# A change to a kernel

A Trainium2 kernel in raw Bass. Each change is traced through the code before it is run; then its result is given, and at the end why.

## The inputs

From the reference program:

~~~python
D_MODEL = 1024
BATCH = 1
SEQ = 512
DEPTH = 1
CHUNK = 64
N_FOX_HEADS = 8
N_SB_HEADS = 8
HEAD_DIM = D_MODEL // (N_FOX_HEADS + N_SB_HEADS)
FOX_WIDTH = N_FOX_HEADS * HEAD_DIM
SB_WIDTH = N_SB_HEADS * HEAD_DIM
MIX_WIDTH = FOX_WIDTH + SB_WIDTH
PROJ_DIM = 3 * FOX_WIDTH + N_FOX_HEADS + 3 * SB_WIDTH
Q_BLOCK = 128
N_EXPERTS = 32
TOP_K = 4
D_FF = D_MODEL
SWIGLU_LIMIT = 7.0
SWIGLU_ALPHA = 1.702
MOE_BLOCK = 128
RMS_EPS = 1e-5
kernel_name = "hymba_fox_stickbreaking_moe_block"
_drawn_inputs = setup_inputs
def setup_inputs(seed: int = 0) -> dict:
    key = jax.random.key(seed)
    ks = jax.random.split(key, 16)
    nrm = jax.random.normal
    L = DEPTH
    x = nrm(ks[0], (BATCH, SEQ, D_MODEL), jnp.float32)
    norm1_g = 1.0 + 0.02 * nrm(ks[1], (L, D_MODEL), jnp.float32)
    w_in = nrm(ks[2], (L, D_MODEL, PROJ_DIM), jnp.float32) * D_MODEL ** -0.5
    b_f = jnp.linspace(1.0, 5.0, N_FOX_HEADS, dtype=jnp.float32)[None, :] + 0.1 * nrm(ks[3], (L, N_FOX_HEADS), jnp.float32)
    g_fox = 1.0 + 0.02 * nrm(ks[4], (L, FOX_WIDTH), jnp.float32)
    g_sb = 1.0 + 0.02 * nrm(ks[5], (L, SB_WIDTH), jnp.float32)
    w_out = nrm(ks[6], (L, MIX_WIDTH, D_MODEL), jnp.float32) * MIX_WIDTH ** -0.5
    norm2_g = 1.0 + 0.02 * nrm(ks[7], (L, D_MODEL), jnp.float32)
    w_router = nrm(ks[8], (L, D_MODEL, N_EXPERTS), jnp.float32) * D_MODEL ** -0.5
    b_router = 0.01 * nrm(ks[9], (L, N_EXPERTS), jnp.float32)
    w1 = nrm(ks[10], (L, N_EXPERTS, D_MODEL, 2 * D_FF), jnp.float32) * D_MODEL ** -0.5
    b1 = 0.01 * nrm(ks[11], (L, N_EXPERTS, 2 * D_FF), jnp.float32)
    w2 = nrm(ks[12], (L, N_EXPERTS, D_FF, D_MODEL), jnp.float32) * D_FF ** -0.5
    b2 = 0.01 * nrm(ks[13], (L, N_EXPERTS, D_MODEL), jnp.float32)
    norm_f_g = 1.0 + 0.02 * nrm(ks[14], (D_MODEL,), jnp.float32)
    return {"x": x, "norm1_g": norm1_g, "w_in": w_in, "b_f": b_f, "g_fox": g_fox,
            "g_sb": g_sb, "w_out": w_out, "norm2_g": norm2_g, "w_router": w_router,
            "b_router": b_router, "w1": w1, "b1": b1, "w2": w2, "b2": b2,
            "norm_f_g": norm_f_g}
def setup_inputs(seed=0):
    import zlib
    import numpy as np
    out = dict(_drawn_inputs(seed))
    spreads = {}
    factors = {'b1': 8.0, 'b2': 8.0, 'norm_f_g': 2.876}
    for name, (base, spread) in spreads.items():
        noise = np.random.default_rng([zlib.crc32(name.encode()), seed]).standard_normal(out[name].shape)
        drawn = base * np.exp(spread * noise) if base else spread * noise
        out[name] = __import__('jax').numpy.asarray(drawn.astype(out[name].dtype))
    for name, factor in factors.items():
        out[name] = (out[name] * factor).astype(out[name].dtype)
    return out
~~~

## The kernel

This version passes the check below. Parts that the changes do not touch are left out, as marked.

~~~python
import concourse.bass as bass
from concourse import mybir
from contextlib import ExitStack
F32 = mybir.dt.float32
F32R = mybir.dt.float32r
BF16 = mybir.dt.bfloat16
I32 = mybir.dt.int32
U32 = mybir.dt.uint32
ACT = mybir.ActivationFunctionType
ALU = mybir.AluOpType
AX = mybir.AxisListType
P = 128
D = 1024
KT = D // P
S = 512
TT = S // P
# ... lines 17 to 19 left out
E = 32
TOPK = 4
EPS = 1e-5
LIMIT = 7.0
ALPHA = 1.702
MASKED = -1e30
BANK = 512
SLOT = 2048
SLOTS = 12
PIECE = 1024
STAGES = 4
# ... lines 31 to 34 left out
ITEMS = E + OVER
# ... lines 36 to 38 left out
W_IN_PIECES, W_OUT_PIECES = TILES, KT
MOE0 = W_IN_PIECES + W_OUT_PIECES
OPROJ_PIECES = W_OUT_PIECES
W1P, W2P = 2 * KT, KT
# ... lines 43 to 76 left out
def build(nc, x, norm1_g, w_in, b_f, g_fox, g_sb, w_out, norm2_g, w_router, b_router, w1, b1, w2, b2,
# ... lines 78 to 82 left out
    with ExitStack() as ctx:
        def sb(name, shape, dt=F32):
            return ctx.enter_context(nc.sbuf_tensor(name, shape, dt))
        def sem(name):
            return ctx.enter_context(nc.semaphore(name))
        tn_d = nc.dram_tensor("tn_scratch", (S, D), F32, kind="Internal").ap()
        x2_d = nc.dram_tensor("x2_scratch", (S, D), F32, kind="Internal").ap()
        ring = sb("ring", [P, SLOTS * SLOT])
        ring_at = nc.sbuf_base - 4 * SLOTS * SLOT
        stage_hi = sb("stage_hi", [P, STAGES, PIECE], F32R)
# ... lines 93 to 95 left out
        qk = sb("qk", [P, 16, S])
        qk_at = nc.sbuf_base - 4 * 16 * S
        room = sb("room", [P, 2560])
        room_at = nc.sbuf_base - 4 * 2560
        identF = sb("identF", [P, P])
# ... lines 101 to 106 left out
        before = sb("before", [P, P], BF16)
# ... lines 108 to 112 left out
        wtab = sb("wtab", [P, ITEMS])
        seltab = sb("seltab", [P, ITEMS])
# ... lines 115 to 119 left out
        def over(name, shape, dt, at):
            return nc.alloc_sbuf_tensor_at(name, shape, dt, offset=at)[:]
        def in_slot(name, shape, dt, z, first=0):
            return over(name, shape, dt, ring_at + 4 * (z * SLOT + first))
# ... lines 124 to 129 left out
        aT_hi = act_hi[:, D:2 * D].rearrange("p (k s) -> p k s", k=KT)
        aT_lo = act_lo[:, D:2 * D].rearrange("p (k s) -> p k s", k=KT)
        def slot(z):
            return ring[:, z * SLOT:(z + 1) * SLOT]
# ... lines 134 to 158 left out
        v_lo = over("v_lo", [P, 2, TT, P], F32R, qk_at + 20480)
        vT = over("vT", [P, S], F32, qk_at + 24576)
        c_all = over("c_all", [P, S], F32R, qk_at + 26624)
        sel8 = over("sel8", [P, NH, P], F32R, qk_at + 28672)
        pbuf = over("pbuf", [P, 2, 2, BANK], F32, room_at)
        tri_raw = over("tri_raw", [P, P], F32, room_at)
# ... lines 165 to 173 stand in the diff
        x2 = [ring[:, 10 * SLOT + t * D:10 * SLOT + (t + 1) * D] for t in range(TT)]
        tn = [qk2[:, i, :] for i in (0, 1, 4, 5)]
        tT = [slot(6 + h).rearrange("p (k t) -> p k t", k=4) for h in range(2)]
        ohslot = over("ohslot", [P, 16, P], F32R, qk_at + 16 * S)
        over_slot = over("over_slot", [P, 16, P], F32R, qk_at + 32 * S)
        pay_at = qk_at + 48 * S + 4 * 1208
        pays = [over("pay01", [P, 8, 3, E], F32R, pay_at), in_slot("pay2", [P, 4, 3, E], F32R, 8, 1632),
                over("pay3", [P, 4, 3, E], F32R, pay_at)]
        over_pay = over("over_pay", [P, 16, 3, WIDE], F32R, pay_at)
# ... lines 183 to 191 stand in the diff
        glu = qk2[:, 1, :]
        lin = qk2[:, 2, :]
        sig = qk2[:, 3, :]
        yout = qk2[:, 4, :]
        gfb = qk2[:, 5, :]
        rt = qk[:, 12:16, :].rearrange("p a t -> p (a t)")
        sq_out = qk2[:, 3, :]
        def part(o, n):
            return rt[:, o:o + n]
        oh = part(0, 512).rearrange("p (a e) -> p a e", e=E)
        lg = part(512, 128)
        w4 = part(640, 16)
# ... lines 204 to 210 left out
        jm = part(788, 16)
        oba_k = part(804, 16)
        nov = part(820, 32)
        incl = part(852, 32)
        oba = part(884, 32)
        w_lo = part(916, 16)
# ... lines 217 to 222 stand in the diff
        obank = bank[6:8]
        fbank = [bank[i] for i in (0, 1, 4, 5, 2, 3, 6, 7)]
        pos_bank = [fbank[1], fbank[5], fbank[7]]
        ss1, rs1, r1 = cols[:, 0:4], cols[:, 4:8], cols[:, 8:12]
# ... lines 227 to 242 left out
        full = [sem(f"slot{z}_full") for z in range(SLOTS)]
        x_in = [sem(f"x_in{t}") for t in range(TT)]
        g1_in, vec_in, wrt_in = sem("g1_in"), sem("vec_in"), sem("wrt_in")
        g2_in, bias_in, gf_in = sem("g2_in"), sem("bias_in"), sem("gf_in")
        consts = sem("consts")
        split_hi, split_lo = sem("split_hi"), sem("split_lo")
        used = sem("pieces_used")
        h_sq, h_rs, h_norm, h_turned, h_hi, h_lo = (sem(n) for n in ("h_sq", "h_rs", "h_norm", "h_turned", "h_hi", "h_lo"))
        proj_hi, proj_lo, vt_copied, v_turned = (sem(n) for n in ("proj_hi", "proj_lo", "vt_copied", "v_turned"))
        f_split, f_mm, f_steps, c_split = sem("f_split"), sem("f_mm"), sem("f_steps"), sem("c_split")
        scored, neg_ready, p_ready, ps_ready = sem("scored"), sem("neg_ready"), sem("p_ready"), sem("ps_ready")
        pt_turned, pt_hi_r, pt_lo_r, pvf_done = sem("pt_turned"), sem("pt_hi_ready"), sem("pt_lo_ready"), sem("pvf_done")
        absz, e_ready, ln_ready, sp_raw, sp_ready = (sem(n) for n in ("absz", "e_ready", "ln_ready", "sp_raw", "sp_ready"))
        loga_ready, a_ready, av_hi_r, av_lo_r, pvs_done = (sem(n) for n in ("loga_ready", "a_ready", "av_hi_ready", "av_lo_ready", "pvs_done"))
        mix_hi, mix_sq, mix_lo, sq_added = sem("mix_hi"), sem("mix_sq"), sem("mix_lo"), sem("sq_added")
        tri_ready = sem("tri_ready")
        ssm_done, oproj, x2_add = sem("ssm_done"), sem("oproj"), sem("x2_add")
        sq_summed = sem("sq_summed")
        rsm_ready, ms_read = sem("rsm_ready"), sem("ms_read")
        x2_in, x2_sq, x2_rs, tn_ready = [sem(f"x2_in{h}") for h in range(2)], sem("x2_sq"), sem("x2_rs"), sem("tn_ready")
        r2_ready = sem("r2_ready")
        x2_out, tn_out = sem("x2_out"), sem("tn_out")
        x2_turned, tT_copied, logits_done, x2_gained = (sem(n) for n in ("x2_turned", "tT_copied", "logits_done", "x2_gained"))
        wrg_ready, lg_mm = sem("wrg_ready"), sem("lg_mm")
        exp_in, exp_out, onehots, pos_mm, counted = (sem(n) for n in ("exp_in", "exp_out", "onehots", "pos_mm", "counted"))
        w_ready, pay_ready, slots_ready, tab_mm, tables, wt_copied = (sem(n) for n in ("w_ready", "pay_ready", "slots_ready", "tab_mm", "tables", "wt_copied"))
# ... lines 269 to 277 stand in the diff
        fin_sq, fin_rs, fin_ready, out_done = (sem(n) for n in ("fin_sq", "fin_rs", "fin_ready", "out_done"))
        fin_in = [sem(f"fin_in{t}") for t in range(TT)]
        steps = {n: sem(n + "_steps") for n in ("pool", "dve")}
        count = {n: 0 for n in steps}
# ... lines 282 to 284 left out
        def link(eng, name, ins):
            count[name] += 1
            ins.then_inc(steps[name], 1)
# ... lines 288 to 290 left out
        def piece_ap(g):
            raw = slot(w_slot(piece_load(g)))
            if g < TILES:
                half = g // 3 % 2
# ... lines 295 to 304 left out
        class Run:
# ... lines 306 to 309 left out
            def split(self, r, j):
                return r * SPLIT + (self.split0 - W2P + j + 1)
# ... lines 312 to 323 left out
        def _(sp):
# ... lines 325 to 342 left out
            def load_w1(e, k, z):
                sp.dma_start(slot(z), w1_d[e, k]).then_inc(full[z], 16)
            for t in range(TT):
                if t % 2 == 0:
                    sp.wait_ge(split_lo, W_IN_PIECES + 2 + t)
                sp.dma_start(x2[t], x_d[t * P:(t + 1) * P, :]).then_inc(x2_in[t // 2], 16)
            sp.wait_ge(split_lo, W_IN_PIECES + 6)
            sp.dma_start(wrt, w_router_d.rearrange("(k p) e -> p k e", p=P)).then_inc(wrt_in, 16)
            sp.dma_start(brb, b_router[0:1, :].partition_broadcast(P)).then_inc(wrt_in, 16)
            sp.dma_start(g2b, norm2_g[0:1, :].partition_broadcast(P)).then_inc(g2_in, 16)
# ... lines 353 to 359 stand in the diff
            sp.wait_ge(ssm_done, 2)
            load_w1(0, 3, moe_slot(3))
            def load_body(e_w1, e_w2, c, waits):
                z = (c + 8) % SLOTS
                if waits is not None:
                    sp.wait_ge(*waits)
                if c < KT:
                    src = w1_d[e_w1, c] if isinstance(e_w1, int) else \
                        w1_d[bass.ds(e_w1, 1), c].rearrange("e p n -> p (e n)")
                    sp.dma_start(slot(z), src).then_inc(full[z], 16)
                else:
                    k = 2 * (c - KT)
                    src = w2_d[e_w2, k:k + 2].rearrange("k p n -> p k n") if isinstance(e_w2, int) else \
                        w2_d[bass.ds(e_w2, 1), k:k + 2].rearrange("e k p n -> p (e k) n")
                    sp.dma_start(slot(z).rearrange("p (k n) -> p k n", k=2), src).then_inc(full[z], 16)
# ... lines 375 to 381 stand in the diff
            sp.wait_ge(logits_done, 1)
            sp.wait_ge(gathered, 16)
            for c in (6, 7):
# ... lines 385 to 394 stand in the diff
            with sp.Fori(2, E) as t:
                for c in range(SLOTS):
                    load_body(t, t - 1, c, MAIN.freed(t - 1, c))
            for c in range(KT, SLOTS):
# ... lines 399 to 406 left out
            with sp.If(n_over > 0):
# ... lines 408 to 411 left out
                for c in range(KT):
                    z = moe_slot(c)
                    sp.wait_ge(*MAIN.freed(E - 1, c + 4))
                    sp.dma_start(slot(z), w1_d[bass.ds(e0, 1), c].rearrange("e p n -> p (e n)")).then_inc(full[z], 16)
# ... lines 416 to 430 left out
            for t in range(TT):
                sp.dma_start(total(t), x2_d[t * P:(t + 1) * P, :]).then_inc(fin_in[t], 16)
# ... lines 433 to 436 left out
            sp.wait_ge(tn_out, 16 * TT)
        @block.gpsimd
        def _(pool):
# ... lines 440 to 449 left out
            def constant(ins):
                made[0] += 1
                ins.then_inc(consts, 1)
# ... lines 453 to 500 left out
            def scatter(i):
# ... lines 502 to 506 left out
                nc.gpsimd.indirect_dma_start(out=x2_d[:, :], out_offset=bass.IndirectOffsetOnAxis(ap=sidx[:, 0:1], axis=0),
                                             in_=yout, in_offset=None, bounds_check=bound, oob_is_err=False,
                                             compute_op=ALU.add).then_inc(scattered, 16)
                pool.wait_ge(scattered, i * 16 + 16)
                pool.sem_inc(yout_free, 1)
            def gained(t):
                pool.wait_ge(x2_add, 2 * TT + 2 * t + 2)
                nc.gpsimd.tensor_tensor(tn[t], x2[t], g2b, ALU.mult).then_inc(x2_gained, 1)
            def payload(g):
# ... lines 516 to 520 left out
                for c, values in enumerate((row1, w_hi.bitcast(F32), w_lo)):
                    ins = nc.gpsimd.tensor_tensor(pays[g][:, :, c, :], oh[:, a:a + n], values[:, a:a + n].unsqueeze(2).to_broadcast([P, n, E]), ALU.mult)
                ins.then_inc(pay_ready, 1)
# ... lines 524 to 528 left out
            gained(3)
            payload(1)
            payload(2)
            pool.wait_ge(tn_out, 16 * TT)
            nc.gpsimd.memset(gath, 0.0).then_inc(gath_zero, 1)
# ... lines 534 to 541 stand in the diff
            def summed(x):
                for n in (16, 8, 4, 2, 1):
                    step(nc.gpsimd.tensor_tensor(x[:, :, 0:n], x[:, :, 0:n], x[:, :, n:2 * n], ALU.add))
            step(nc.gpsimd.tensor_tensor(over_oba, oh, oba.unsqueeze(1).to_broadcast([P, 16, E]), ALU.mult))
            summed(over_oba)
            step(nc.gpsimd.tensor_tensor(oba_k, over_oba[:, :, 0], jm, ALU.add))
# ... lines 548 to 553 left out
            pool.wait_ge(x2_out, 16 * TT)
# ... lines 555 to 572 left out
        def _(act):
            def hi(dst, src, wait_full, wait_used):
                if wait_full is not None:
                    act.wait_ge(*wait_full)
                if wait_used is not None:
                    act.wait_ge(used, wait_used)
                nc.scalar.copy(dst, src).then_inc(split_hi, 1)
# ... lines 580 to 585 left out
            def h_scale(t):
# ... lines 587 to 589 left out
                nc.scalar.activation(rs1[:, t:t + 1], ss1[:, t:t + 1], ACT.Ln, scale=1.0 / D, bias=epsc).then_inc(h_sq, 1)
# ... lines 591 to 608 left out
            def proj_evac(tile):
                p, r = divmod(tile, 3)
                b = bank[4 + (tile + (tile >= F_AT)) % 2]
                act.wait_ge(used, tile + 1)
                if r == 2:
                    if p:
                        act.wait_ge(v_turned, p)
                    nc.scalar.copy(vT[:], b).then_inc(vt_copied, 1)
# ... lines 617 to 621 left out
            def v_evac(p):
# ... lines 623 to 626 left out
                nc.scalar.copy(v_hi[:, p % 2], b.rearrange("p (t d) -> p t d", t=TT)).then_inc(proj_hi, 1)
# ... lines 628 to 648 left out
            def fox_exp(s):
# ... lines 650 to 656 left out
                for m in range(2):
                    ins = nc.scalar.activation(pbuf[:, b, m, 0:n], zpair[b][:, m, 0:n], ACT.Exp,
                                               bias=negmax[:, 2 * b + m:2 * b + m + 1],
                                               accum_out=rsum[:, 2 * b + m:2 * b + m + 1])
                ins.then_inc(p_ready, 1)
# ... lines 662 to 670 left out
            def mix_evac(kind, c):
                hi_t = stick_hi if kind else fox_hi
                act.wait_ge(*((pvs_done, TT * (c + 1)) if kind else (pvf_done, c + 1)))
                for m in range(2):
                    half = slice(64 * m, 64 * m + 64)
                    nc.scalar.activation(hi_t[half, c, :], obank[m][half, :], ACT.Copy,
                                         scale=gmix[half, 4 * kind + c:4 * kind + c + 1]).then_inc(mix_hi, 1)
# ... lines 678 to 681 left out
                for m in range(2):
                    half = slice(64 * m, 64 * m + 64)
                    dst = sq_new if c else sq_sum[kind]
                    nc.scalar.activation(dst[half, :], obank[m][half, :], ACT.Square).then_inc(mix_sq, 1)
# ... lines 686 to 696 left out
            nc.scalar.copy(wf_hi[:].rearrange("p k (g c) -> p k g c", g=4)[:, :, :, 0:NH],
                           wfraw[:].unsqueeze(2).to_broadcast([P, KT, 4, NH])).then_inc(f_split, 1)
# ... lines 699 to 709 left out
            for s in range(STEPS + 1):
# ... lines 711 to 726 left out
                    forget_gate()
                if s == STICK + 3:
                    scale_of_norm(1)
                if TT < s < STICK + TT and s % TT == 1:
# ... lines 731 to 739 stand in the diff
            def squares_of(t):
                act.wait_ge(x2_add, 2 * TT + 2 * t + 2)
                nc.scalar.activation(sq_out, x2[t], ACT.Square, accum_out=ss2[:, t:t + 1]).then_inc(x2_sq, 1)
            def root(t):
                act.wait_ge(x2_sq, t + 1)
                nc.scalar.activation(rs2[:, t:t + 1], ss2[:, t:t + 1], ACT.Ln, scale=1.0 / D, bias=epsc).then_inc(x2_rs, 1)
                act.wait_ge(x2_rs, t + 1)
                nc.scalar.activation(r2[:, t:t + 1], rs2[:, t:t + 1], ACT.Exp, scale=-0.5).then_inc(r2_ready, 1)
            def normal(t):
                act.wait_ge(x2_gained, t + 1)
# ... lines 750 to 768 left out
            squares_of(3)
            turned(6)
            turned(7)
            root(3)
# ... lines 773 to 781 stand in the diff
                   (full[z], turns) if h == 0 else None, used_at)
            def x_evac(t):
                act.wait_ge(x_turned, t + 1)
                nc.scalar.copy(xT_hi[:, 0:4, :], bank[6][:].rearrange("p (k t) -> p k t", k=4)).then_inc(xT_hi_r, 1)
                nc.scalar.copy(xT_hi[:, 4:8, :], bank[7][:].rearrange("p (k t) -> p k t", k=4)).then_inc(xT_hi_r, 1)
            def a_evac(t):
                act.wait_ge(a_turned, t + 1)
                for h in range(2):
                    nc.scalar.copy(aT_hi[:, 4 * h:4 * h + 4, :], bank[6 + h][:].rearrange("p (k t) -> p k t", k=4)).then_inc(aT_hi_r, 1)
            def gate(t):
                act.wait_ge(clipped, 2 * t + 1)
                wait(act, act_made, t)
                nc.scalar.activation(sig, glu, ACT.Gelu_apprx_sigmoid).then_inc(sig_done, 1)
            def y_evac(t, used_at):
                act.wait_ge(used, used_at)
                act.wait_ge(yout_free, t + 1)
                act.wait_ge(weight_ready, t + 1)
                for h in range(2):
                    ins = nc.scalar.activation(yout[:, h * BANK:(h + 1) * BANK], bank[4 + h][:], ACT.Copy,
                                               scale=wcol[:])
                ins.then_inc(y_ready, 1)
            def run_items(run):
                q0, n, b, T0 = run.first, run.n, run.base, run.turn0
                ub = b - OPROJ_PIECES
                def turns(z, k):
# ... lines 807 to 813 stand in the diff
                    else:
                        hi_moe(j, z, turns(z, T0 + 1), ub + j - STAGES + 1)
                gate(q0)
                x_evac(q0 + 1)
                if b == MOE0:
                    act.wait_ge(over_copied, 1)
                    nc.scalar.copy(wtab[:, E:ITEMS], bank[5][:, P + WIDE:P + WIDE + OVER]).then_inc(over_copied, 1)
# ... lines 821 to 852 left out
            for t in range(TT):
# ... lines 854 to 856 left out
                nc.scalar.activation(rs3[:, t:t + 1], ss3[:, t:t + 1], ACT.Sqrt, scale=1.0 / D, bias=epsc).then_inc(fin_rs, 1)
        @block.vector
        def _(dve):
            def chained(ins):
                link(dve, "dve", ins)
            def loose(ins):
                count["dve"] += 1
                ins.then_inc(steps["dve"], 1)
            def lo(dst, src, hi_ap, g1):
                dve.wait_ge(split_hi, g1)
                nc.vector.tensor_tensor(dst, src, hi_ap.bitcast(F32), ALU.subtract).then_inc(split_lo, 1)
# ... lines 868 to 870 left out
            def h_scaled(t):
                dve.wait_ge(h_rs, t + 1)
                nc.vector.scalar_tensor_tensor(out=xs[t], in0=xs[t], scalar=r1[:, t:t + 1], in1=g1b,
                                               op0=ALU.mult, op1=ALU.mult).then_inc(h_norm, 1)
            def h_rest(j):
# ... lines 876 to 878 left out
                nc.vector.tensor_tensor(hT_lo[a], bank[j].rearrange("p (k t) -> p k t", k=4),
                                        hT_hi[a].bitcast(F32), ALU.subtract).then_inc(h_lo, 1)
# ... lines 881 to 891 left out
            def proj_lo_part(tile):
# ... lines 893 to 895 left out
                if r == 2:
                    if p >= 2:
                        dve.wait_ge(*((pvs_done, TT * (p - 1)) if p < 6 else (pvf_done, p - 5)))
                    nc.vector.tensor_tensor(v_lo[:, p % 2], b.rearrange("p (t d) -> p t d", t=TT),
                                            v_hi[:, p % 2].bitcast(F32), ALU.subtract).then_inc(proj_lo, 1)
# ... lines 901 to 904 left out
                nc.vector.scalar_tensor_tensor(out=l[:, p % 2, :], in0=b, scalar=1.0 if r else HD ** -0.5,
                                               in1=h[:, p % 2, :].bitcast(F32), op0=ALU.mult, op1=ALU.subtract).then_inc(proj_lo, 1)
            def forget_gate(part):
                if part == 0:
                    dve.wait_ge(f_mm, 1)
                    nc.vector.tensor_scalar(f_sum[:], bank[5], bfc, None, ALU.add).then_inc(f_steps, 1)
                    dve.wait_ge(f_steps, 1)
                    nc.vector.scalar_tensor_tensor(out=f_neg[:], in0=f_sum[:], scalar=-1.0, in1=f_sum[:], op0=ALU.mult, op1=ALU.min).then_inc(f_steps, 1)
# ... lines 913 to 916 left out
                else:
                    nc.vector.tensor_copy(c_all[:], f_sum[:]).then_inc(c_split, 1)
                    dve.wait_ge(c_split, 1)
                    for g in (1, 3):
                        r = slice(32 * g, 32 * g + 32)
                        ins = nc.vector.tensor_tensor(c_all[r, :], f_sum[r, :], c_all[r, :].bitcast(F32), ALU.subtract)
                    ins.then_inc(c_split, 1)
# ... lines 924 to 953 left out
            def fox_scale(s):
# ... lines 955 to 957 left out
                for m in range(2):
                    ins = nc.vector.tensor_scalar(pbuf[:, b, m, 0:n], pbuf[:, b, m, 0:n],
# ... lines 960 to 967 left out
            def mix_lo_part(kind, c):
                hi_t, lo_t = (stick_hi, stick_lo) if kind else (fox_hi, fox_lo)
                done = 2 * (4 * (1 - kind) + c)
                for m in range(2):
                    half = slice(64 * m, 64 * m + 64)
# ... lines 973 to 976 left out
                if c:
                    if c > 1:
                        dve.wait_ge(sq_added, 3 * (1 - kind) + c - 1)
                    ins = nc.vector.tensor_tensor(sq_sum[kind][:], sq_sum[kind][:], sq_new[:], ALU.add).then_inc(sq_added, 1)
# ... lines 981 to 983 left out
            def add_oproj(half, j, b):
# ... lines 985 to 990 left out
                nc.vector.scalar_tensor_tensor(out=dst, in0=b, scalar=rm[:, o + t:o + t + 1], in1=dst,
                                               op0=ALU.mult, op1=ALU.add).then_inc(x2_add, 1)
            for g in range(1, STAGES):
                lo_early(g)
                if g == STAGES - 1:
# ... lines 996 to 1001 left out
                    nc.vector.tensor_tensor(wf_lo[:].rearrange("p k (g c) -> p k g c", g=4)[:, :, :, 0:NH],
                                            wfraw[:].unsqueeze(2).to_broadcast([P, KT, 4, NH]),
                                            wf_hi[:].bitcast(F32).rearrange("p k (g c) -> p k g c", g=4)[:, :, :, 0:NH],
                                            ALU.subtract).then_inc(f_split, 1)
# ... lines 1006 to 1051 left out
            nc.vector.tensor_tensor(wrg, wrt, g2col.unsqueeze(2).to_broadcast([P, KT, E]), ALU.mult).then_inc(wrg_ready, 1)
# ... lines 1053 to 1055 left out
            def lists(g):
# ... lines 1057 to 1072 left out
                nc.vector.tensor_tensor(w4[:, a].rearrange("p (t k) -> p t k", k=TOPK), v84[:, :, 0:TOPK],
                                        v84[:, :, 0:1].to_broadcast([P, n, TOPK]), ALU.subtract).then_inc(exp_in, 1)
# ... lines 1075 to 1078 left out
                with nc.allow_low_precision(reason="the sum of at most one 1 and zeros is exact"):
                    nc.vector.tensor_reduce(chosen[:, ts[0] * E:(ts[0] + n) * E].rearrange("p (t e) -> p t e", e=E),
                                            oh[:, a].rearrange("p (t k) e -> p t e k", k=TOPK), AX.X, ALU.add).then_inc(onehots, 1)
            def softmax(g):
# ... lines 1083 to 1091 left out
                nc.vector.tensor_tensor(w_lo[:, a], w4[:, a], w_hi[:, a].bitcast(F32), ALU.subtract).then_inc(w_ready, 1)
            def slots(g):
# ... lines 1094 to 1098 left out
                chained(nc.vector.tensor_tensor(pick[:, 0:TOPK * n].rearrange("p (t k) e -> p t k e", k=TOPK),
                                                oh[:, a].rearrange("p (t k) e -> p t k e", k=TOPK),
                                                pos.unsqueeze(2).to_broadcast([P, n, TOPK, E]), ALU.mult))
                chained(nc.vector.tensor_reduce(pos_k[:, a], pick[:, 0:TOPK * n], AX.X, ALU.add))
                nc.vector.tensor_tensor(ohslot[:, a], iotas[:].unsqueeze(1).to_broadcast([P, TOPK * n, P]),
# ... lines 1104 to 1113 stand in the diff
            softmax(0)
            lists(1)
            slots(0)
            softmax(1)
            lists(2)
# ... lines 1119 to 1129 stand in the diff
                chained(nc.vector.tensor_tensor_scan(incl, nov, ones[:, 0:E], 0.0, ALU.add, ALU.mult))
                chained(nc.vector.tensor_tensor(oba, incl, nov, ALU.subtract))
                chained(nc.vector.tensor_scalar(jk, pos_k, float(P), None, ALU.is_ge))
                for j in (2, 3):
                    chained(nc.vector.scalar_tensor_tensor(out=jk, in0=pos_k, scalar=float(j * P), in1=jk, op0=ALU.is_ge, op1=ALU.add))
                chained(nc.vector.scalar_tensor_tensor(out=slot_k, in0=jk, scalar=-float(P), in1=pos_k, op0=ALU.mult, op1=ALU.add))
                chained(nc.vector.tensor_scalar(none, jk, 0.0, -float(S), ALU.is_equal, ALU.mult))
                nc.vector.scalar_tensor_tensor(out=jm, in0=jk, scalar=-1.0, in1=none, op0=ALU.add, op1=ALU.add).then_inc(over_in, 1)
                dve.wait_ge(wt_copied, 1)
                chained(nc.vector.tensor_tensor(wtab[:, 0:E], wtab[:, 0:E], bank[5][:, 2 * E:3 * E], ALU.add))
            def over_lists():
# ... lines 1141 to 1145 left out
                nc.vector.tensor_tensor(over_hit, iotas[:, 0:WIDE].unsqueeze(1).to_broadcast([P, 16, WIDE]),
                                        oba_k.unsqueeze(2).to_broadcast([P, 16, WIDE]), ALU.is_equal).then_inc(over_cmp, 1)
            def over_tables():
                chained(nc.vector.tensor_scalar(seltab[:, E:ITEMS], eidx, pmod, None, ALU.is_equal))
                chained(nc.vector.tensor_scalar(eidtab[0:1, 0:OVER], eidx[0:1, :], E - 1.0, None, ALU.min))
                chained(nc.vector.tensor_copy(novi[:], incl[0:1, E - 1:E]))
                dve.wait_ge(over_mm, 1)
# ... lines 1153 to 1159 stand in the diff
            def turned_lo(dst_lo, dst_hi, ready, done, t):
                for h in range(2):
                    n = 4
                    dve.wait_ge(ready, t * 2 + (h + 1))
                    nc.vector.tensor_tensor(dst_lo[:, 4 * h:4 * h + n, :], bank[6 + h][:, 0:n * P].rearrange("p (k t) -> p k t", k=n),
                                            dst_hi[:, 4 * h:4 * h + n, :].bitcast(F32), ALU.subtract).then_inc(done, 1)
            def at_col(tab, i, rows=P):
                return tab[0:rows, i:i + 1] if isinstance(i, int) else tab[0:rows, bass.ds(i, 1)]
# ... lines 1168 to 1176 stand in the diff
            def clip(t, part_, used_at):
                if part_ == 0:
                    dve.wait_ge(used, used_at)
                    wait(dve, sig_done, t)
                    for h in range(2):
                        ins = nc.vector.tensor_scalar(glu[:, h * BANK:(h + 1) * BANK], bank[h][:], LIMIT, None, ALU.min)
                else:
                    wait(dve, a_turned, t)
                    for h in range(2):
                        ins = nc.vector.tensor_scalar(lin[:, h * BANK:(h + 1) * BANK], bank[2 + h][:], LIMIT, -LIMIT,
                                                      ALU.min, ALU.max)
                ins.then_inc(clipped, 1)
            def gated(t):
                dve.wait_ge(sig_done, t + 1)
                dve.wait_ge(clipped, t * 2 + 2)
                nc.vector.scalar_tensor_tensor(out=lin, in0=lin, scalar=1.0, in1=sig, op0=ALU.add, op1=ALU.mult).then_inc(act_made, 1)
            def run_items(run):
                q0, n, b = run.first, run.n, run.base
# ... lines 1195 to 1206 stand in the diff
                        over_lists()
                if b == MOE0:
                    dve.wait_ge(over_made, 1)
                clip(q0, 0, ub + W1P)
                clip(q0, 1, ub + W1P)
                turned_lo(xT_lo, xT_hi, xT_hi_r, xT_lo_r, q0 + 1)
                if b == MOE0:
                    over_tables()
                def body(r, first=False, last=False):
                    t = r + q0
                    for j in range(W1P + W2P):
                        lo_moe(j, (j // 2 + 8) % SLOTS, run.split(r, j))
# ... lines 1219 to 1225 stand in the diff
                        if j == 12:
                            turned_lo(aT_lo, aT_hi, aT_hi_r, aT_lo_r, t - 1)
                        if j == 17:
                            clip(t, 0, r * 24 + (ub - 8 + W1P))
# ... lines 1230 to 1236 left out
                body(n - 1, last=True)
                gated(q0 + n - 1)
                turned_lo(aT_lo, aT_hi, aT_hi_r, aT_lo_r, q0 + n - 1)
                for j in range(W2P):
# ... lines 1241 to 1247 stand in the diff
            with dve.If(n_over > 0):
                run_items(REST)
            dve.wait_ge(gf_in, 16)
            def final(t):
# ... lines 1252 to 1254 left out
                nc.vector.scalar_tensor_tensor(out=acc, in0=acc, scalar=r3[:, t:t + 1], in1=gfb, op0=ALU.mult,
                                               op1=ALU.mult).then_inc(fin_ready, 1)
# ... lines 1257 to 1259 left out
        def _(pe):
# ... lines 1261 to 1272 left out
            def project(tile, k):
# ... lines 1274 to 1283 left out
                if k == KT - 1:
                    mm.then_inc(used, 1)
# ... lines 1286 to 1298 left out
            def z_scores(s):
# ... lines 1300 to 1307 left out
                for w, x in ((k_hi, q_hi), (k_hi, q_lo), (k_lo, q_hi)):
                    for m in range(2):
                        half = slice(64 * m, 64 * m + 64)
# ... lines 1311 to 1336 left out
            def scores(s):
# ... lines 1338 to 1349 left out
                for w, x in ((q_hi, k_hi), (q_hi, k_lo), (q_lo, k_hi)):
                    for m in range(2):
                        half = slice(64 * m, 64 * m + 64)
                        pe.matmul(zb[m][:, 0:n], w[half, b, i * P:(i + 1) * P], x[half, b, 0:n],
                                  start=False, stop=False, skip_group_check=True)
                for m in range(2):
                    half = slice(64 * m, 64 * m + 64)
# ... lines 1357 to 1442 left out
            pe.wait_ge(split_lo, MOE0 - 1)
# ... lines 1444 to 1452 left out
            pe.wait_ge(split_lo, MOE0)
# ... lines 1454 to 1514 left out
            mm.then_inc(counted, 1)
            table(2)
            def over_table():
                pe.wait_ge(over_made, 1)
                pe.wait_ge(wt_copied, 1)
# ... lines 1520 to 1523 left out
            def turn_x(t):
                pe.wait_ge(gathered, t * 16 + 16)
                for k in range(KT):
                    mm = pe.transpose(bank[6 + k // 4][:, k % 4 * P:(k % 4 + 1) * P], gath[:, k * P:(k + 1) * P], identF[:])
                mm.then_inc(x_turned, 1)
            def turn_a(t):
                pe.wait_ge(act_made, t + 1)
                for k in range(KT):
                    mm = pe.transpose(bank[6 + k // 4][:, k % 4 * P:(k % 4 + 1) * P], lin[:, k * P:(k + 1) * P], identF[:])
                mm.then_inc(a_turned, 1)
            def bias_1(t):
                pe.wait_ge(sel1_r, t + 1)
                wait(pe, clipped, t * 2)
                for c in (0, 2, 1, 3):
# ... lines 1538 to 1561 stand in the diff
                turn_x(q0 + 1)
                if b == MOE0:
                    over_table()
                def body(r, last=False):
                    t = r + q0
                    bias_1(t)
                    pe.wait_ge(xT_lo_r, t * 2 + 2)
                    for j in range(W1P):
                        multiply(j, run.split(r, j), xT_hi, xT_lo, j // 2, 2 * (j % 2), j >= W1P - 2)
                        if j == 8:
                            turn_a(t - 1)
# ... lines 1573 to 1591 stand in the diff
            with pe.If(n_over > 0):
                run_items(REST)
_INS = ["x", "norm1_g", "w_in", "b_f", "g_fox", "g_sb", "w_out", "norm2_g", "w_router", "b_router",
        "w1", "b1", "w2", "b2", "norm_f_g"]
def kernel(**inputs):
# ... lines 1597 to 1609 left out
~~~

## The check

Each version is built for the chip and then run in the instruction-level simulator with its race detector on. The run must end, and the outputs must be finite and agree with the reference within bounds. A version can fail by a data race, a semaphore race, a deadlock, NaN or inf, wrong values, a read of memory that it has not written, or a refusal by the build. The simulator fills memory that was never written with NaN and refuses most reads of bytes that still belong to an earlier tile.

## Change 1, to the kernel above

~~~diff
--- before.py
+++ after.py
@@ -165,9 +165,8 @@
         one_raw = over("one_raw", [P, P], F32, room_at + 512)
         f_max = over("f_max", [P, S], F32, room_at + 8192)
         bias1 = over("bias1", [P, D], F32R, room_at)
-        bias2 = over("bias2", [P, BANK], F32R, room_at + 4096)
+        wdT = over("wdT", [P, S], F32R, room_at + 4096)
         sel1 = over("sel1", [P, P], F32R, room_at + 6144)
-        sel2 = over("sel2", [P, P], F32R, room_at + 6656)
         sq_sum = [f_sum, f_neg]
         sq_new = f_max
         qk2 = qk[:].rearrange("p (a b) t -> p a (b t)", b=2)
@@ -183,9 +182,13 @@
         w_hi = over("w_hi", [P, 16], F32R, qk_at + 48 * S + 4 * 936)
         over_oba = qk[:, 4, :].rearrange("p (a e) -> p a e", e=E)
         over_le = qk[:, 5, 0:OVER * E].rearrange("p (i e) -> p i e", e=E)
+        dense_k = qk[:, 4, :].rearrange("p (a e) -> p a e", e=E)
+        dense = qk[:, 6, 0:3 * TT * E].rearrange("p (t r e) -> p t r e", r=3, e=E)
+        folded = [qk[:, 8 + n, :] for n in range(4)]
         over_hit = qk[:, 7, 0:16 * WIDE].rearrange("p (a n) -> p a n", n=WIDE)
         b1raw = slot(9)[:, 0:D]
-        b2raw = slot(9)[:, D:D + BANK]
+        b2raw = slot(9)[:, D:2 * D]
+        b2r = in_slot("b2r", [P, D], F32R, 8)
         g2b = slot(8)[:, 0:D]
         small = slot(8)[:, D:2 * D]
         gath = qk2[:, 0, :]
@@ -217,6 +220,7 @@
         pick = part(952, 256).rearrange("p (a e) -> p a e", e=E)
         none = part(1976, 16)
         eidx = part(1992, OVER)
+        cnt = part(2008, E)
         zpair = [ctx.enter_context(nc.psum_tensor(f"zpair{i}", [P, 2, BANK], F32)) for i in range(2)]
         bank = [zpair[i // 2][:, i % 2, :] for i in range(4)]
         bank += [ctx.enter_context(nc.psum_tensor(f"bank{i}", [P, BANK], F32))[:] for i in range(4, 8)]
@@ -269,9 +273,11 @@
         over_in, over_item, over_cmp, over_made, over_mm, over_copied, over_ready = (
             sem(n) for n in ("over_in", "over_item", "over_cmp", "over_made", "over_mm", "over_copied", "over_ready"))
         bias_hi, bias_lo = sem("bias_hi"), sem("bias_lo")
+        dense_r, dense_mm, wdT_hi, wdT_lo = sem("dense_ready"), sem("dense_mm"), sem("wdT_hi"), sem("wdT_lo")
+        fold_mm, fold_out, fold_added, cnt_copied = sem("fold_mm"), sem("fold_out"), sem("fold_added"), sem("cnt_copied")
         gath_zero = sem("gath_zero")
         idx_copied, gathered, x_turned, xT_hi_r, xT_lo_r = (sem(n) for n in ("idx_copied", "gathered", "x_turned", "xT_hi_ready", "xT_lo_ready"))
-        sel1_r, sel2_r, sel1_used, clipped, sig_done, act_made = (sem(n) for n in ("sel1_ready", "sel2_ready", "bias1_added", "clipped", "sig_done", "act_made"))
+        sel1_r, sel1_used, clipped, sig_done, act_made = (sem(n) for n in ("sel1_ready", "bias1_added", "clipped", "sig_done", "act_made"))
         weight_ready = sem("weight_ready")
         a_turned, aT_hi_r, aT_lo_r, y_ready = (sem(n) for n in ("a_turned", "aT_hi_ready", "aT_lo_ready", "y_ready"))
         sidx_copied, scattered, all_scattered, yout_free = (sem(n) for n in ("sidx_copied", "scattered", "all_scattered", "yout_free"))
@@ -353,7 +359,8 @@
             sp.wait_ge(split_lo, W_IN_PIECES + 8)
             for g in range(4):
                 sp.dma_start(b1raw[32 * g:32 * g + 32, :], b1[0][:, g // 2 * D:(g // 2 + 1) * D]).then_inc(bias_in, 16)
-                sp.dma_start(b2raw[32 * g:32 * g + 32, :], b2[0][:, g // 2 * BANK:(g // 2 + 1) * BANK]).then_inc(bias_in, 16)
+                if g < 3:
+                    sp.dma_start(b2raw[32 * g:32 * g + 32, :], b2[0]).then_inc(bias_in, 16)
             sp.wait_ge(pvf_done, PAIRS)
             for c in range(3):
                 load_w1(0, c, moe_slot(c))
@@ -375,7 +382,6 @@
             for t in range(TT):
                 sp.wait_ge(tn_ready, t + 1)
                 sp.dma_start(tn_d[t * P:(t + 1) * P, :], tn[t]).then_inc(tn_out, 16)
-                sp.dma_start(x2_d[t * P:(t + 1) * P, :], x2[t]).then_inc(x2_out, 16)
             sp.wait_ge(oproj, 16)
             for c in (4, 5):
                 load_w1(0, c, moe_slot(c))
@@ -385,10 +391,13 @@
                 load_w1(0, c, moe_slot(c))
             for c in range(SLOTS):
                 if c == 0:
-                    sp.wait_ge(tables, 1)
+                    sp.wait_ge(fold_mm, 2 * TT)
                 if c == 1:
-                    sp.wait_ge(bias_lo, 4)
+                    sp.wait_ge(bias_lo, 3)
                 if c == 2:
+                    for t in range(TT):
+                        sp.wait_ge(fold_added, 2 * t + 2)
+                        sp.dma_start(x2_d[t * P:(t + 1) * P, :], x2[t]).then_inc(x2_out, 16)
                     sp.wait_ge(x2_out, 16 * TT)
                     sp.wait_ge(x2_turned, 2 * TT)
                 load_body(1, 0, c, None if c < 4 else MAIN.freed_first(c - 4))
@@ -534,8 +543,17 @@
             pool.sem_inc(yout_free, 1)
             pool.wait_ge(gath_zero, 1)
             pool.wait_ge(tables, 1)
+            def fold_add(n):
+                t, h = n // 2, n % 2
+                pool.wait_ge(fold_out, n + 1)
+                half = x2[t][:, h * BANK:(h + 1) * BANK]
+                nc.gpsimd.tensor_tensor(half, half, folded[n % 4], ALU.add).then_inc(fold_added, 1)
             gather(0)
+            for n in range(4):
+                fold_add(n)
             gather(1)
+            for n in range(4, 8):
+                fold_add(n)
             pool.wait_ge(over_in, 1)
             def step(ins):
                 link(pool, "pool", ins)
@@ -731,9 +749,8 @@
                     mix_evac(1, s // TT - 1)
             mix_evac(0, PAIRS - 1)
             scale_of_norm(0)
-            act.wait_ge(bias_in, 128)
+            act.wait_ge(bias_in, 112)
             nc.scalar.copy(bias1[:], b1raw).then_inc(bias_hi, 1)
-            nc.scalar.copy(bias2[:], b2raw).then_inc(bias_hi, 1)
             def turned(j):
                 act.wait_ge(x2_turned, j + 1)
                 nc.scalar.copy(tT[j % 2][:, :, j // 2 * P:(j // 2 + 1) * P], fbank[j].rearrange("p (k t) -> p k t", k=4)).then_inc(tT_copied, 1)
@@ -773,9 +790,21 @@
             normal(3)
             weights_exp(1)
             weights_exp(2)
+            act.wait_ge(x2_gained, TT)
+            nc.scalar.copy(b2r[0:96, :], b2raw[0:96, :]).then_inc(bias_hi, 1)
             nc.scalar.preload_act_table_set("gelu_apprx_sigmoid_and_others")
-            act.wait_ge(tables, 1)
-            nc.scalar.copy(wtab[:, 0:E], bank[5][:, E:2 * E]).then_inc(wt_copied, 1)
+            def fold_head():
+                act.wait_ge(tables, 1)
+                nc.scalar.copy(wtab[:, 0:E], bank[5][:, E:2 * E]).then_inc(wt_copied, 1)
+                act.wait_ge(dense_mm, 1)
+                nc.scalar.copy(wdT[0:96, :], bank[4][0:96, :]).then_inc(wdT_hi, 1)
+            def fold_evac(n):
+                act.wait_ge(fold_mm, n + 1)
+                if n == 0:
+                    act.wait_ge(tn_out, 16 * TT)
+                if n >= 4:
+                    act.wait_ge(fold_added, n - 3)
+                nc.scalar.copy(folded[n % 4], bank[n % 4]).then_inc(fold_out, 1)
             def hi_moe(j, z, turns, used_at):
                 h = j % 2
                 hi(stage_hi[:, j % STAGES, :], slot(z)[:, h * PIECE:(h + 1) * PIECE],
@@ -807,7 +836,14 @@
                     return 16 * (loads_before(z) + k)
                 for j in range(W1P):
                     if j == STAGES:
+                        if b == MOE0:
+                            fold_head()
+                            for n in range(4):
+                                fold_evac(n)
                         x_evac(q0)
+                        if b == MOE0:
+                            for n in range(4, 8):
+                                fold_evac(n)
                     z = moe_slot(j // 2)
                     if b == MOE0 and j < STAGES:
                         hi_moe(j, z, turns(z, T0 + 1), None)
@@ -1104,10 +1140,9 @@
                                         pos_k[:, a].unsqueeze(2).to_broadcast([P, TOPK * n, P]), ALU.is_equal).then_inc(slots_ready, 1)
             for j in range(6):
                 add_oproj(1, j, fbank[j])
-            dve.wait_ge(bias_hi, 2)
+            dve.wait_ge(bias_hi, 1)
             for r in (slice(32, 64), slice(96, 128)):
                 nc.vector.tensor_tensor(bias1[r, :], b1raw[r, :], bias1[r, :].bitcast(F32), ALU.subtract).then_inc(bias_lo, 1)
-                nc.vector.tensor_tensor(bias2[r, :], b2raw[r, :], bias2[r, :].bitcast(F32), ALU.subtract).then_inc(bias_lo, 1)
             add_oproj(1, 6, fbank[6])
             lists(0)
             add_oproj(1, 7, fbank[7])
@@ -1119,11 +1154,17 @@
             slots(1)
             softmax(2)
             slots(2)
+            dve.wait_ge(counted, 1)
+            nc.vector.tensor_copy(cnt, bank[1][:, 2 * E:3 * E]).then_inc(cnt_copied, 1)
             dve.wait_ge(tab_mm, 3)
             nc.vector.tensor_scalar(gtab[:, 0:E], bank[5][:, 0:E], AWAY, None, ALU.add).then_inc(tables, 1)
+            chained(nc.vector.tensor_tensor(dense_k, oh, w4.unsqueeze(2).to_broadcast([P, 16, E]), ALU.mult))
+            for r in range(3):
+                ins = nc.vector.tensor_reduce(dense[:, :, r, :], dense_k.rearrange("p (t k) e -> p t e k", k=TOPK), AX.X, ALU.add)
+            ins.then_inc(dense_r, 1)
+            dve.wait_ge(bias_hi, 2)
+            nc.vector.tensor_tensor(b2r[64:96, :], b2raw[64:96, :], b2r[64:96, :].bitcast(F32), ALU.subtract).then_inc(bias_lo, 1)
             def overflow():
-                cnt = bank[1][:, 2 * E:3 * E]
-                dve.wait_ge(counted, 1)
                 chained(nc.vector.tensor_scalar(nov, cnt, float(P), None, ALU.is_gt))
                 for j in (2, 3):
                     chained(nc.vector.scalar_tensor_tensor(out=nov, in0=cnt, scalar=float(j * P), in1=nov, op0=ALU.is_gt, op1=ALU.add))
@@ -1153,7 +1194,6 @@
                 nc.vector.tensor_scalar(gtab[:, E:ITEMS], bank[5][:, P:P + OVER], AWAY, None, ALU.add).then_inc(over_copied, 1)
                 dve.wait_ge(over_copied, 2)
                 nc.vector.tensor_tensor(wtab[:, E:ITEMS], wtab[:, E:ITEMS], bank[5][:, P + 2 * WIDE:P + 2 * WIDE + OVER], ALU.add).then_inc(over_ready, 1)
-            overflow()
             def lo_moe(j, z, at):
                 h = j % 2
                 lo(stage_lo[:, j % STAGES, :], slot(z)[:, h * PIECE:(h + 1) * PIECE], stage_hi[:, j % STAGES, :], at)
@@ -1168,9 +1208,6 @@
             def select1(i):
                 wait(dve, sel1_used, i)
                 nc.vector.tensor_copy(sel1[:], at_col(seltab, i).to_broadcast([P, P])).then_inc(sel1_r, 1)
-            def select2(i, used_at):
-                dve.wait_ge(used, used_at)
-                nc.vector.tensor_copy(sel2[:], at_col(seltab, i).to_broadcast([P, P])).then_inc(sel2_r, 1)
             def weights(i):
                 wait(dve, y_ready, i)
                 nc.vector.tensor_copy(wcol[:], at_col(wtab, i)).then_inc(weight_ready, 1)
@@ -1195,12 +1232,15 @@
                 ub = b - OPROJ_PIECES
                 select1(q0)
                 for j in range(W1P):
+                    if j == 2 and b == MOE0:
+                        dve.wait_ge(wdT_hi, 1)
+                        nc.vector.tensor_tensor(wdT[32:64, :], bank[4][32:64, :], wdT[32:64, :].bitcast(F32), ALU.subtract).then_inc(wdT_lo, 1)
                     if j == STAGES:
                         turned_lo(xT_lo, xT_hi, xT_hi_r, xT_lo_r, q0)
+                        if b == MOE0:
+                            overflow()
+                        weights(q0)
                     lo_moe(j, moe_slot(j // 2), run.split0 + j + 1)
-                    if j == 2:
-                        select2(q0, ub)
-                        weights(q0)
                     if j == 4:
                         select1(q0 + 1)
                     if j == 8 and b == MOE0:
@@ -1219,7 +1259,6 @@
                         if j == 1:
                             gated(t - 1)
                         if j == 5 and not first:
-                            select2(t - 1, r * 24 + (ub - 8))
                             weights(t - 1)
                         if j == 7 and not last:
                             select1(t + 1)
@@ -1241,7 +1280,6 @@
                     c = (24 * n - 8) // 2 + j // 2
                     lo_moe(j, moe_slot(c), run.split(n, j))
                     if j == 0:
-                        select2(q0 + n - 1, ub + 24 * n - 8)
                         weights(q0 + n - 1)
             run_items(MAIN)
             n_over = dve.value_load(novi[0:1, 0:1], min_val=0, max_val=OVER)
@@ -1538,24 +1576,45 @@
                     half = slice(64 * (c // 2), 64 * (c // 2) + 64)
                     mm = pe.matmul(bank[c][:], sel1[half, :], bias1[half, c % 2 * BANK:(c % 2 + 1) * BANK], start=True, stop=False)
                 mm.then_inc(sel1_used, 1)
-            def bias_2(t):
-                pe.wait_ge(sel2_r, t + 1)
+            def second_free(t):
                 wait(pe, y_ready, t)
                 pe.wait_ge(over_ready, 1)
-                for c in range(2):
-                    half = slice(64 * c, 64 * c + 64)
-                    pe.matmul(bank[4 + c][:], sel2[half, :], bias2[half, :], start=True, stop=False)
-            def multiply(j, at, T_hi, T_lo, k, b0, stop):
+            def dense_turn():
+                pe.wait_ge(dense_r, 1)
+                for t in range(TT):
+                    mm = pe.transpose(bank[4][0:96, t * P:(t + 1) * P], dense[:, t].rearrange("p r e -> p (r e)"), identF[:])
+                mm.then_inc(dense_mm, 1)
+            def fold(n):
+                t, h = n // 2, n % 2
+                if n == 0:
+                    pe.wait_ge(wdT_lo, 1)
+                    pe.wait_ge(bias_lo, 3)
+                    pe.wait_ge(cnt_copied, 1)
+                if n >= 4:
+                    pe.wait_ge(fold_out, n - 3)
+                pe.matmul(bank[n % 4], wdT[0:96, t * P:(t + 1) * P], b2r[0:96, h * BANK:(h + 1) * BANK],
+                          start=True, stop=True).then_inc(fold_mm, 1)
+            def multiply(j, at, T_hi, T_lo, k, b0, stop, start=False):
                 pe.wait_ge(split_lo, at)
                 for (w, m) in ((T_hi, stage_hi), (T_hi, stage_lo), (T_lo, stage_hi)):
                     for h in range(2):
                         mm = pe.matmul(bank[b0 + h][:], w[:, k, :], m[:, j % STAGES, h * BANK:(h + 1) * BANK],
-                                       start=False, stop=stop and w is T_lo)
+                                       start=start and w is T_hi and m is stage_hi, stop=stop and w is T_lo)
                 mm.then_inc(used, 1)
             def run_items(run):
                 q0, n, b, T0 = run.first, run.n, run.base, run.turn0
-                bias_1(q0)
-                turn_x(q0)
+                if b == MOE0:
+                    dense_turn()
+                    for n in range(4):
+                        fold(n)
+                    turn_x(q0)
+                    for n in range(4, 8):
+                        fold(n)
+                    pe.wait_ge(fold_out, 8)
+                    bias_1(q0)
+                else:
+                    bias_1(q0)
+                    turn_x(q0)
                 pe.wait_ge(xT_lo_r, 2 * q0 + 2)
                 for j in range(W1P):
                     multiply(j, run.split0 + j + 1, xT_hi, xT_lo, j // 2, 2 * (j % 2), j >= W1P - 2)
@@ -1573,19 +1632,19 @@
                     pe.wait_ge(aT_lo_r, t * 2)
                     if not last:
                         turn_x(t + 1)
-                    bias_2(t - 1)
+                    second_free(t - 1)
                     for j in range(W2P):
-                        multiply(j, run.split(r, W1P + j), aT_hi, aT_lo, j, 4, j == KT - 1)
+                        multiply(j, run.split(r, W1P + j), aT_hi, aT_lo, j, 4, j == KT - 1, j == 0)
                 body(1)
                 with pe.Fori(2, n - 1) as r:
                     body(r)
                 body(n - 1, last=True)
                 turn_a(q0 + n - 1)
                 pe.wait_ge(aT_lo_r, 2 * (q0 + n))
-                bias_2(q0 + n - 1)
+                second_free(q0 + n - 1)
                 for j in range(W2P):
-                    multiply(j, run.split(n, j), aT_hi, aT_lo, j, 4, j == KT - 1)
-            pe.wait_ge(bias_lo, 4)
+                    multiply(j, run.split(n, j), aT_hi, aT_lo, j, 4, j == KT - 1, j == 0)
+            pe.wait_ge(bias_lo, 2)
             run_items(MAIN)
             pe.wait_ge(over_ready, 1)
             n_over = pe.value_load(novi[0:1, 0:1], min_val=0, max_val=OVER)
~~~

### Trace

1. Hunks in order.
 - Buffers: `bias2` and `sel2` go; `wdT` lies at room_at+4096, 2048 bytes. New views: `dense_k` (qk row 4), `dense` (row 6), `folded` (rows 8 to 11), `b2r` (ring slot 8), a wider `b2raw` (slot 9), `cnt` (part 2008).
 - Semaphores: eight new, `sel2_r` gone.
 - SP: three full-width b2 loads, `bias_in` 112; the x2 stores move to c == 2 after `fold_added`; c == 0 waits `fold_mm` 8.
 - Pool: eight `fold_add` around `gather(1)`.
 - ScalarE: `b2r` copy, `fold_head`, `fold_evac` at j == STAGES of `run_items`.
 - VectorE: `cnt` copy, dense table, `b2r` low part, `wdT` low part at j == 2, `overflow` moved to j == 4, `weights` moved.
 - PE: `second_free`, `dense_turn`, `fold`, `start` in `multiply`, a new prologue in `run_items`.

2. Layout. `wdT` covers room bytes 4096 to 6143 and `sel1` 6144 to 6655: no overlap. `bias1` ends at 4096. `cnt` takes 2008 to 2039 of 2048. `eidx` starts at 1992 and would run into `cnt` only with more than 16 overflow items; the value of OVER is on a left-out line, so nothing is claimed from it. `b2r` fills the first 1024 words of slot 8, below `pay2` at 1632.

3. Who writes `b2r`, and when? It replaces `g2b`, whose last reader is Pool's `gained(3)`; `act.wait_ge(x2_gained, TT)` covers that. Rows 0 to 95 are written, then VectorE rewrites 64 to 95 after `bias_hi` 2. PE reads 0:96 after `bias_lo` 3 (two `bias1` increments and this one). Slot 8 is reloaded only after `fold_mm` 8, and slot 9 after `bias_lo` 3. Both overwrites are ordered.

4. The bias rows. Four b1 loads and three b2 loads, 7*16 = 112, agree with `act.wait_ge(bias_in, 112)`. The three 32-row groups of `dense` are equal copies; after the transpose, rows 32:64 become the low part and 64:96 stay high. The three products are hi*hi, lo*hi and hi*lo. Sound.

5. Fold banks. `dense_turn` writes bank 4, partitions 0 to 95. ScalarE copies it after `dense_mm`, and VectorE reads 32:64 after `wdT_hi`. `fold(n)` writes bank n%4: n = 0 waits `cnt_copied`, which protects bank 1's counts; n = 4 waits `fold_out` 1 and n = 7 waits 4, so the evacuation precedes the overwrite. `pe.wait_ge(fold_out, 8)` precedes `bias_1(q0)`, which rewrites banks 0 to 3. No collision in these lines.

6. Does the prologue lock up? ScalarE splits pieces j = 0 to 3, whose used-wait is None, then runs `fold_head` at j == 4. VectorE at j == 2 waits `wdT_hi` 1, which needs `dense_mm`, which needs `dense_r`, issued earlier on VectorE. PE fold(0..3), `turn_x`, fold(4..7); ScalarE fold_evac(0..3), `x_evac`, fold_evac(4..7): the orders match. Pool adds 0..3 after gather(0) and 4..7 after gather(1), and fold_evac(4) waits `fold_added` 1. `over_in` is raised at j == 4 of VectorE, and Pool meets its wait after the adds. No cycle here.

7. `folded` rows 8 to 11 held tn[2] and tn[3]; `fold_evac(0)` waits `tn_out` 64. Rows 8 and 9 later become `yout`: the first y_evac needs PE's second half, gated by `over_ready`. VectorE raises that after its overflow tables, which use Pool steps queued behind all eight adds. Ordered on the printed lines.

8. PE `run_items` names. It starts with `q0, n, b, T0 = run.first, run.n, run.base, run.turn0`. With b == MOE0 it then executes `for n in range(4): fold(n)` and `for n in range(4, 8): fold(n)` in the same function. These are plain loops, so they rebind the local `n`; it is 7 afterwards. `fold` takes `n` as a parameter and is itself right. Is `n` read later? Yes: `with pe.Fori(2, n - 1) as r`, `body(n - 1, last=True)`, `turn_a(q0 + n - 1)`, `2 * (q0 + n)`, `second_free(q0 + n - 1)` and `run.split(n, j)`.

9. What should n be for MAIN? SP loads w1 in `sp.Fori(2, E)` and its overflow part waits on `MAIN.freed(E - 1, ...)`, so MAIN has 32 items. PE now runs body(1), body(2) to body(5), then body(6, last=True): 7 items in all. ScalarE's `run_items` has the same fault: `q0, n, b, T0 = ...` followed by `for n in range(4): fold_evac(n)` and `for n in range(4, 8)`, again 7. Its later uses of n are on left-out lines, so the verdict rests on PE.

10. VectorE's `run_items` has no such loop and keeps n = 32. First trips: body(1) and a middle trip, body(4), agree on both engines. At the end, PE's body(6, last=True) skips `turn_x(7)`, then `turn_a(6)` follows and `pe.wait_ge(aT_lo_r, 14)`. VectorE is then in its body(7). There `gated(6)` at j == 1 yields `act_made` 7, so `turn_a(6)` can go.

11. VectorE's low part for item 6, `turned_lo(aT_lo, ..., t - 1)`, comes only at j == 12 of body(7). Before that it must do lo_moe for j = 0 to 12, each waiting on `split_hi`. The split stages are four deep: `hi_moe` past the fourth waits on `used`, as `ub + j - STAGES + 1` shows in the printed prologue. PE is the engine that raises `used`, and it stands at `aT_lo_r` 14. So ScalarE can supply four more pieces, VectorE stops near j == 4, j == 12 is never reached, and PE waits for ever. Even were PE let through, 25 items would have no products, so VectorE's `clip` waits on `used` and SP's `freed` waits for later experts could not be met.

12. Could anything be reported earlier? Steps 3 to 7 find ordered accesses, and a loop with bounds 2 and 6 is legal to build. `start=j == 0` in the second half opens banks 4 and 5 on the first product only, which is what the Trainium skill's PSUM page asks of an accumulation group. Wrong numbers cannot be compared in a run that does not end.

13. Weighing: the rebound `n` is certain on every schedule and stops PE after 7 of 32 items while VectorE and SP expect all of them. The forecast is a hang in the MoE loop.

Verdict before the run: it deadlocks (chance of passing: 3 in 100).

### Result

The version deadlocked.

~~~text
DeadlockException: Deadlock detected!
simulate(): machine quiescent with 41 timeline(s) still parked — deadlock:
  core 0 I-1948: parked on SemWait { wait: SyncWait { sync_type: semaphore, id: 125, ant_name: Some("pieces_used"), wait_mode: sem_ge_imm, wait_value: Some(184), wait_reg: None }, receive_overhead_ns: 4 }
  core 0 I-3430: parked on SemWait { wait: SyncWait { sync_type: semaphore, id: 215, ant_name: Some("xT_hi_ready"), wait_mode: sem_ge_reg, wait_value: None, wait_reg: Some("DVE_tmp_3427") }, receive_overhead_ns: 7 }
  core 0 I-6639: parked on SemWait { wait: SyncWait { sync_type: semaphore, id: 124, ant_name: Some("split_lo"), wait_mode: sem_ge_imm, wait_value: Some(191), wait_reg: None }, receive_overhead_ns: 29 }
~~~

## Trying a fix

Steps 8 and 9 found this. Message (3 of 41 entries): VectorE's register wait on `xT_hi_ready` is item 7's `turned_lo`, which PE's truncated count skips; `split_lo` 191 is likely PE's body(6), `pieces_used` 184 likely ScalarE's. Renaming both engines' loop variables restores `run.n`.

~~~diff
--- before.py
+++ after.py
@@ -839,10 +839,10 @@
                         if b == MOE0:
                             fold_head()
-                            for n in range(4):
-                                fold_evac(n)
+                            for f in range(4):
+                                fold_evac(f)
                         x_evac(q0)
                         if b == MOE0:
-                            for n in range(4, 8):
-                                fold_evac(n)
+                            for f in range(4, 8):
+                                fold_evac(f)
                     z = moe_slot(j // 2)
                     if b == MOE0 and j < STAGES:
@@ -1606,9 +1606,9 @@
                 if b == MOE0:
                     dense_turn()
-                    for n in range(4):
-                        fold(n)
+                    for f in range(4):
+                        fold(f)
                     turn_x(q0)
-                    for n in range(4, 8):
-                        fold(n)
+                    for f in range(4, 8):
+                        fold(f)
                     pe.wait_ge(fold_out, 8)
                     bias_1(q0)
~~~

With `f` as the loop variable, PE and ScalarE keep `run.n`, so their loops, last items and piece counts match VectorE and SP again. The fold order, its semaphores and every buffer stay as they were. The prologue already ran through to the sixth loop body, which speaks for its waits. What remains is a fault the hang hid: wrong values from the folded bias, or a late reuse of `folded` rows by `gfb`. The printed lines show neither. Chance of passing: 85 in 100.

The patched version passed the check.

The run confirms that the renaming removes the hang and that nothing it hid fails this check; the patched version was not run on a chip. It cures the fault, adds no order and gives up nothing. The ScalarE hunk and the PE hunk were not tested apart. The cause's "which PE's truncated count skips" is loose: PE skips `turn_x(7)`, and `turned_lo` is VectorE's. Its readings of all three waits rest in part on left-out lines, and the value in the register of the `xT_hi_ready` wait is not printed.

## Why change 1 failed

The rule comes from the code: the variable of a Python `for` statement rebinds the function's local of the same name, and engines that wait for each other's items have to emit matching numbers of them. Before the change, the printed loops over pieces in both `run_items` used `j`, so `n` kept `run.n`. A chip would hang too (not run): the Trainium skill's page on debugging hangs lists unsatisfiable semaphore waits as a cause.

The trace in hindsight. Step 8 decided it, and step 9 found the same fault on ScalarE.

Step 10, "VectorE is then in its body(7)", is false: it is in body(6), likely waiting for `xT_hi_ready` 15 (the register's value is not printed), because PE skips `turn_x(7)`. Its "`turn_a(6)` can go" falls too: PE stops earlier.

Step 11, "it stands at `aT_lo_r` 14", is false: PE is likely the engine parked on `split_lo` 191, still in body(6). "VectorE stops near j == 4" is false: it stops after j == 21 of body(6), if `split0` is 32. "ScalarE can supply four more pieces" falls too, if the wait on `pieces_used` is `y_evac(5)`: ScalarE is parked there.

Step 13, "stops PE after 7 of 32 items", is false: two W2 pieces of item 5 (if `split0` is 32) and the second half of item 6 are still missing.

ScalarE's use of `n` rested on left-out lines; the immediate 184 fits 7. The patched version has the fold prologue otherwise unchanged, which settles the doubts in steps 2 to 7 for this check.

To carry over. When a change adds a Python loop inside a function that emits one engine's instructions, check whether its loop variable rebinds a local that later lines read, and where that local is a count, compare it with the other engines' copies.
